# A change to a kernel

A Trainium2 kernel in Tile for eight cores. Each change is traced through the code before it is run; then its result is given, and at the end why.

## The inputs

From the reference program:

~~~python
D_MODEL = 1024
BATCH = 1
SEQ = 1024
DEPTH = 1
HEAD_DIM = 64
A_HEADS = 8
A_KV = 2
A_REP = A_HEADS // A_KV
A_WINDOW = 128
A_BLOCK = 128
B_HEADS = 8
B_KV = 2
B_REP = B_HEADS // B_KV
CMP_LEN = 32
CMP_STRIDE = 16
CMP_HIDDEN = 256
SEL_BLOCK = 64
SEL_TOPN = 16
SEL_Q_CHUNK = 64
B_WINDOW = 512
B_WIN_BLOCK = 128
N_BUCKETS = 32
MAX_EXACT = 16
MAX_DIST = 128
TOTAL_HEADS = A_HEADS + B_HEADS
N_GROUPS = 4
EXPERTS_PER_GROUP = 8
N_EXPERTS = N_GROUPS * EXPERTS_PER_GROUP
TOP_K_IN_GROUP = 2
EXPERT_FF = 512
MOE_BLOCK = 128
RMS_EPS = 1e-5
NEG = -1e30
FORCE = 1e9
A_QW = A_HEADS * HEAD_DIM
A_KVW = A_KV * HEAD_DIM
B_QW = B_HEADS * HEAD_DIM
B_KVW = B_KV * HEAD_DIM
IN_SIZES = (A_QW, A_KVW, A_KVW, B_QW, B_KVW, B_KVW, B_KVW, B_KVW, B_KVW, B_KVW, 3 * B_HEADS, 2 * D_MODEL)
IN_COLS = sum(IN_SIZES)
kernel_name = "hybrid_swa_sink_nsa_hier_moe"
_drawn_inputs = setup_float32
def setup_float32(seed: int = 0) -> dict:
    key = jax.random.key(0)
    keys = iter(jax.random.split(key, 24))
    nrm = lambda shape, scale: jax.random.normal(next(keys), shape, jnp.float32) * scale
    L = DEPTH
    return {
        "x": nrm((BATCH, SEQ, D_MODEL), 1.0),
        "rel_bias": nrm((N_BUCKETS, TOTAL_HEADS), 0.5),
        "norm_mix": 1.0 + nrm((L, D_MODEL), 0.1),
        "w_in": nrm((L, D_MODEL, IN_COLS), D_MODEL ** -0.5),
        "a_sinks": nrm((L, A_HEADS), 0.5),
        "cmp_pos_k": nrm((L, CMP_LEN, HEAD_DIM), 0.5),
        "cmp_w1_k": nrm((L, CMP_LEN * HEAD_DIM, CMP_HIDDEN), (CMP_LEN * HEAD_DIM) ** -0.5),
        "cmp_w2_k": nrm((L, CMP_HIDDEN, HEAD_DIM), CMP_HIDDEN ** -0.5),
        "cmp_pos_v": nrm((L, CMP_LEN, HEAD_DIM), 0.5),
        "cmp_w1_v": nrm((L, CMP_LEN * HEAD_DIM, CMP_HIDDEN), (CMP_LEN * HEAD_DIM) ** -0.5),
        "cmp_w2_v": nrm((L, CMP_HIDDEN, HEAD_DIM), CMP_HIDDEN ** -0.5),
        "w_br_a": nrm((L, A_QW, D_MODEL), A_QW ** -0.5),
        "w_br_b": nrm((L, B_QW, D_MODEL), B_QW ** -0.5),
        "w_out": nrm((L, D_MODEL, D_MODEL), D_MODEL ** -0.5),
        "norm_ffn": 1.0 + nrm((L, D_MODEL), 0.1),
        "w_group": nrm((L, D_MODEL, N_GROUPS), D_MODEL ** -0.5),
        "b_group": nrm((L, N_GROUPS), 0.01),
        "w_expert": nrm((L, D_MODEL, N_EXPERTS), D_MODEL ** -0.5),
        "b_expert": nrm((L, N_EXPERTS), 0.01),
        "w1": nrm((L, N_EXPERTS, D_MODEL, EXPERT_FF), D_MODEL ** -0.5),
        "w3": nrm((L, N_EXPERTS, D_MODEL, EXPERT_FF), D_MODEL ** -0.5),
        "w2": nrm((L, N_EXPERTS, EXPERT_FF, D_MODEL), EXPERT_FF ** -0.5),
        "norm_final": 1.0 + nrm((D_MODEL,), 0.1),
    }
def setup_float32(seed=0):
    import zlib
    import numpy as np
    out = dict(_drawn_inputs(seed))
    spreads = {}
    factors = {'a_sinks': 6.97, 'b_group': 3.968, 'b_expert': 4.384}
    for name, (base, spread) in spreads.items():
        noise = np.random.default_rng([zlib.crc32(name.encode()), seed]).standard_normal(out[name].shape)
        drawn = base * np.exp(spread * noise) if base else spread * noise
        out[name] = __import__('jax').numpy.asarray(drawn.astype(out[name].dtype))
    for name, factor in factors.items():
        out[name] = (out[name] * factor).astype(out[name].dtype)
    return out
def setup_inputs():
    return {k: jnp.asarray(v).astype(jnp.bfloat16) for k, v in setup_float32(0).items()}
~~~

## The kernel

This version passes the check below. Parts that the changes do not touch are left out, as marked.

~~~python
import math
import ml_dtypes
import numpy as np
import concourse.bass as bass
from concourse import mybir
from concourse.libnrt import PhysicalAddress, get_dma_mask_from_physical, logical_to_physical_core_id
BF = mybir.dt.bfloat16
F32 = mybir.dt.float32
I32 = mybir.dt.int32
U32 = mybir.dt.uint32
ALU = mybir.AluOpType
ACTF = mybir.ActivationFunctionType
AX = mybir.AxisListType
GROUPS = [list(range(8))]
NEG = -1e30
EPS = 1e-5
S = 1024
D = 1024
P = 128
DBG = False
CAP = 96
# ... lines 22 to 36 left out
def _constants():
    c = {}
    c["ident"] = _bf(np.eye(128))
    c["flip"] = _bf(np.eye(128)[::-1])
    c["identf"] = np.eye(128, dtype=np.float32)
    n = np.arange(384) - 127
    oh = np.zeros((33, 2, 384), np.float32)
    for which, lim in ((0, 128), (1, 10**6)):
        ok = (n >= 0) & (n < lim)
        oh[_bucket(n)[ok], which, np.arange(384)[ok]] = 1.0
        oh[32, which, ~ok] = NEG
    full = np.concatenate([oh, oh[:, :, ::-1]], axis=1)
# ... lines 49 to 61 left out
    c["iotab"] = _bf(np.tile(np.arange(128), (128, 1)))
# ... lines 63 to 69 left out
def kernel(tc, ins, outs):
    nc = tc.nc
    V, A, G, T, Y = nc.vector, nc.scalar, nc.gpsimd, nc.tensor, nc.sync
# ... lines 73 to 85 left out
    with ExitStack() as top:
        wp = top.enter_context(tc.sbuf_pool(name="weights", bufs=1))
        hold = top.enter_context(tc.sbuf_pool(name="hold", bufs=1))
        es1 = top.enter_context(ExitStack())
        cp = es1.enter_context(tc.sbuf_pool(name="consts", bufs=1))
        hp = es1.enter_context(tc.sbuf_pool(name="post", bufs=1))
# ... lines 92 to 95 left out
        psS = esp.enter_context(tc.psum_pool(name="psS", bufs=2))
        psT = esp.enter_context(tc.psum_pool(name="psT", bufs=2))
        psO = esp.enter_context(tc.psum_pool(name="psO", bufs=2))
        E = mybir.EngineType
        ordered = top.enter_context(ExitStack())
        ordered.enter_context(tc.manual_schedule(engines={E.PE, E.Activation, E.DVE, E.Pool, E.SP}))
# ... lines 102 to 104 left out
        zt = hold.tile([P, D], BF, name="zt")
        V.memset(zt[:], 0.0)
        xts = [xp.tile([P, D], BF, name="xt", bufs=8) for _ in range(8)]
        def load_x(i):
            Y.dma_start(out=xts[i][:], in_=x[0, i * P:(i + 1) * P, :])
        ident = hold.tile([P, P], BF, name="ident")
# ... lines 111 to 119 left out
        mhalf = hold.tile([P, 8], F32, name="mhalf")
        V.memset(mhalf[:], -0.5)
        mhalf2 = cp.tile([P, 1], F32, name="mhalf2")
        onesm = hold.tile([P, P], BF, name="onesm")
        V.memset(onesm[:], 1.0)
        wrb = hold.tile([P, 8, 40], BF, name="wrb")
        V.memset(wrb[:], 0.0)
        rb_b = hold.tile([P, 40], BF, name="rb_b")
        V.memset(rb_b[:], NEG)
# ... lines 129 to 131 left out
        Y.dma_start(out=ident[:], in_=cd["ident"][:, :])
        load_x(1)
        Y.dma_start(out=gnorm[:], in_=ins["norm_mix"][0, :].rearrange("(k p) -> k p", p=P))
        A.activation(out=mhalf2[:], in_=mhalf[:, 0:1], func=ACTF.Square)
        for c0, col in ((64, kcol), (0, kcol + 128)):
            A.dma_start(out=wKV[:, :, c0:c0 + 64], in_=w_in[0, :, bass.ds(col, 64)].rearrange("(k p) c -> p k c", p=P))
# ... lines 138 to 144 left out
        identf = hold.tile([P, P], F32, name="identf")
        Y.dma_start(out=identf[:], in_=cd["identf"][:, :])
# ... lines 147 to 171 left out
        xres = hp.tile([P, D], BF, name="xres")
        gffn = hold.tile([P, D], BF, name="gffn")
        gfin = hold.tile([P, D], BF, name="gfin")
        iota = hold.tile([P, P], F32, name="iota")
        iotab = hold.tile([P, P], BF, name="iotab")
        tri = hold.tile([P, P], BF, name="tri")
        tok = hold.tile([P, 8, 4, 5], BF, name="tok")
        slotc = hold.tile([P, 2], F32, name="slotc")
        def late_loads():
# ... lines 181 to 183 left out
            Y.dma_start(out=iotab[:], in_=cd["iotab"][:, :])
# ... lines 185 to 187 left out
            with nc.allow_non_contiguous_dma("router weights"):
                Y.dma_start(out=wrb[:, :, 0:4], in_=ins["w_group"][0].rearrange("(k p) g -> p k g", p=P))
                Y.dma_start(out=wrb[:, :, 8:40], in_=ins["w_expert"][0].rearrange("(k p) g -> p k g", p=P))
            Y.dma_start(out=rb_b[:, 0:4], in_=ins["b_group"][0, :].partition_broadcast(P))
            Y.dma_start(out=rb_b[:, 8:40], in_=ins["b_expert"][0, :].partition_broadcast(P))
# ... lines 193 to 195 left out
        part0 = nc.dram_tensor("moe_part0", [S + P, 512], BF)
        part1 = nc.dram_tensor("moe_part1", [S + P, 512], BF)
        hn_all = nc.dram_tensor("hn_all", [S, D], BF)
        w1s, w3s, w2s = {}, {}, {}
        nbank = [0]
        def bank(shape, dt):
            nbank[0] += 1
            if nbank[0] % 2:
                return psT.tile(shape, dt, name="st", tag="st")
            return psO.tile(shape, dt, name="ot", tag="ot")
        pw = psS.tile([P, 1024], F32, name="sp")
        def warm(n):
            for _ in range(n):
                T.matmul(pw[:, 0:512], lhsT=zt[:, 0:P], rhs=zt[:, 0:512], start=True, stop=True)
# ... lines 210 to 214 left out
        rps = psS.tile([P, 1024], F32, name="sp")
        onesf = cp.tile([P, P], F32, name="onesf")
        V.memset(onesf[:], 1.0)
        junk2 = hold.tile([P, D], BF, name="junk2")
        junk3 = gffn
        def square(i):
            A.activation(out=junk2[:], in_=xts[i][:], func=ACTF.Square, scale=1.0 / 32.0, accum_out=ss[:, i:i + 1])
        def square_v(i):
            V.scalar_tensor_tensor(out=junk3[:], in0=xts[i][:], scalar=1.0 / 1024.0, in1=xts[i][:], op0=ALU.mult, op1=ALU.mult, accum_out=ss[:, i:i + 1])
        def root(i, n):
            V.tensor_scalar(out=rstd[:, i:i + n], in0=ss[:, i:i + n], scalar1=EPS, scalar2=None, op0=ALU.add)
            G.tensor_tensor(out=rstd[:, i:i + n], in0=rstd[:, i:i + n], in1=mhalf[:, 0:n], op=ALU.pow)
        def spread(i, eng):
            dg = dgs[:, i, :]
            eng.tensor_scalar(out=dg, in0=identf[:], scalar1=rstd[:, i:i + 1], scalar2=None, op0=ALU.mult)
            T.matmul(rps[:, i * P:(i + 1) * P], lhsT=onesf[:], rhs=dg, start=True, stop=True)
        tps = {}
        def turn(i):
            tps[i] = bank([P, 8, P], BF)
            for k in range(8):
                T.transpose(out=tps[i][:, k, :], in_=xts[i][:, k * P:(k + 1) * P], identity=ident[:])
        def keep(i, eng):
            (A.copy if eng is A else V.tensor_copy)(out=xT[:, :, i * P:(i + 1) * P], in_=tps[i][:])
# ... lines 238 to 259 left out
        def gain(w, c0, c1):
            G.tensor_tensor(out=w[:, :, c0:c1], in0=w[:, :, c0:c1], in1=(g8col if w is wQ else gcolf)[:].unsqueeze(2).to_broadcast([P, 8, c1 - c0]), op=ALU.mult)
        def project(h, w, pp=None, ks=range(8)):
            pp = bank([P, 512], F32) if pp is None else pp
            for k in ks:
                T.matmul(pp[:], lhsT=w[:, k, :], rhs=xT[:, k, h * 512:(h + 1) * 512], start=(k == 0), stop=(k == 7))
            return pp
        def keep_rows(dst, pp, lo, n, h):
            V.tensor_tensor(out=dst, in0=pp[lo:lo + n, :], in1=rrow[lo:lo + n, h * 512:(h + 1) * 512], op=ALU.mult)
        def project_t(h, w, m):
            pv = bank([P, 512], F32)
# ... lines 271 to 274 left out
        def keep_t(dst, pv, h, m):
            V.tensor_tensor(out=dst, in0=pv, in1=rstd[:, 4 * h:4 * h + 4].unsqueeze(2).to_broadcast([P, 4, m]), op=ALU.mult)
        for t, val in ((kS, 1.0), (kW, 1.0), (qB, 0.0)):
            G.memset(t[64:96, :], val)
# ... lines 279 to 284 left out
        gp = bank([P, 8], BF)
        T.transpose(out=gp[:], in_=gnorm[:], identity=ident[0:8, 0:8])
        V.tensor_copy(out=gcolf[:], in_=gp[:])
        keep(1, V)
        V.tensor_scalar(out=g8col[:], in0=gcolf[:], scalar1=0.125, scalar2=None, op0=ALU.mult)
# ... lines 290 to 302 left out
        for hh in range(2):
            T.matmul(pw[0:2, hh * 512:hh * 512 + 384], lhsT=relh[:], rhs=distoh[:, hh * 384:(hh + 1) * 384], start=True, stop=True)
        for hh in range(2):
            A.copy(out=br[:, hh, :], in_=pw[0:2, hh * 512:hh * 512 + 384])
# ... lines 307 to 326 left out
        A.copy(out=rrow[:, 0:512], in_=rps[:, 0:512])
        A.copy(out=rrow[:, 512:1024], in_=rps[:, 512:1024])
# ... lines 329 to 332 left out
        for hh in range(2):
            Y.dma_start(out=scr[hh:hh + 1, :], in_=br[hh:hh + 1, hh, :])
        for hh in range(2):
            for dl in range(2):
                src = scr[hh, :]
                Y.dma_start(out=btile[:, hh, (1 - dl) * 128:(2 - dl) * 128],
# ... lines 339 to 342 left out
        def release(dst, src):
            G.tensor_copy(out=dst, in_=src)
# ... lines 345 to 357 left out
        V.tensor_scalar(out=hrstd[:], in0=rstd[:], scalar1=0.5, scalar2=None, op0=ALU.mult)
        V.tensor_copy(out=ccol[:], in_=ccol_b[:])
        V.tensor_copy(out=sinkc[:], in_=sink_b[:])
        V.tensor_scalar(out=nsink[:], in0=sinkc[:], scalar1=-1.0, scalar2=None, op0=ALU.mult)
        V.tensor_scalar(out=qB[64:65, :], in0=kS[64:65, :], scalar1=ccol[64:65, :], scalar2=None, op0=ALU.mult)
        A.activation(out=gate[:], in_=gate[:], func=ACTF.Tanh, scale=0.5)
        V.tensor_scalar(out=gate[:], in0=gate[:], scalar1=1.0, scalar2=0.5, op0=ALU.add, op1=ALU.mult)
        pt = bank([P, 512], BF)
        T.transpose(out=pt[:, 0:32], in_=posn[:], identity=ident[0:32, 0:32])
        for n, t in enumerate((kck, kcv)):
            V.tensor_copy(out=t[0:64, 1024:1056], in_=pt[64 * n:64 * n + 64, 0:32])
            V.tensor_copy(out=t[64:128, 1024:1055], in_=pt[64 * n:64 * n + 64, 1:32])
        mgs = hp.tile([P, 8, 256], BF, name="mgs")
        tg = hp.tile([P, 2048], BF, name="tg")
        def merge_gate(c):
            pg = bank([P, 512], F32)
# ... lines 374 to 376 left out
            for ii in range(2):
                A.activation(out=mgs[:, 2 * c + ii, :], in_=pg[:, ii * 256:(ii + 1) * 256], func=ACTF.Tanh, scale=hrstd[:, 2 * c + ii:2 * c + ii + 1])
        merge_gate(0)
        merge_gate(1)
        esx.close()
        pTp = es1.enter_context(tc.sbuf_pool(name="pT", bufs=1))
        for e in range(3):
            w1s[e] = wp.tile([P, 8, 512], BF, name=f"w1_{e}")
            w3s[e] = wp.tile([P, 8, 512], BF, name=f"w3_{e}")
        def load_w(e, which, src):
            t = (w1s, w2s, w3s)[which - 1][e]
            release(t[0:1, 0, 0:1], src)
            Y.dma_start(out=t[:, :, :], in_=ins[f"w{which}"][0, e].rearrange("(k p) f -> p k f", p=P))
        late_loads()
        for pt_ in (part0, part1):
# ... lines 392 to 395 left out
        def turn_values(kd, v):
            pt = psT.tile([P, 8, 64], BF, name="st", tag="st")
            for i in range(8):
                T.transpose(out=pt[:, i, :], in_=recv[0:64, slot(kd), i * P:(i + 1) * P], identity=ident[0:64, 0:64])
            V.tensor_copy(out=v[:], in_=pt[:])
        csl = slot(1)
        V.tensor_copy(out=kA[0:64, :], in_=recv[64:128, slot(0), :])
        A.copy(out=kck[0:64, 0:1024], in_=recv[64:128, csl, :])
        V.tensor_copy(out=kck[64:128, 0:1023], in_=recv[64:128, csl, 1:1024])
        V.tensor_copy(out=kcv[0:64, 0:1024], in_=recv[0:64, csl, :])
        V.tensor_copy(out=kcv[64:128, 0:1023], in_=recv[0:64, csl, 1:1024])
        G.tensor_copy(out=kS[0:64, :], in_=recv[64:128, slot(2), :])
        G.tensor_copy(out=kW[0:64, :], in_=recv[64:128, slot(3), :])
        w2p = wp.tile([P, 2, 4, D], BF, name="w2p", tag="late")
        w2s[0], w2s[1] = w2p[:, 0], w2p[:, 1]
        osend = hp.tile([P, 8, P], BF, name="osend")
        orecv = hp.tile([P, 2, 8, 64], BF, name="orecv")
# ... lines 413 to 417 left out
        def near(sp, c, n, i, q, k, hh):
            b0 = i + 1 - n // P
            T.matmul(sp[:, c:c + n], lhsT=flip[:], rhs=btile[:, hh, 256 - n:256], start=True, stop=False)
            T.matmul(sp[:, c:c + n], lhsT=q[0:64, i * P:(i + 1) * P], rhs=k[0:64, b0 * P:b0 * P + n], start=False, stop=True)
        oA = psO.tile([P, 8, 64], F32, name="ot", tag="ot")
        def a_scores(g):
            sp = psS.tile([P, 1024], F32, name="sp")
            for ii in range(4):
                i = 4 * g + ii
                if i:
                    near(sp, ii * 256, 256, i, qA, kA, 0)
                else:
                    near(sp, 0, 128, 0, qA, kA, 0)
                    near(sp, 128, 128, 0, qA, kA, 0)
            ng = negA[:, 4 * g:4 * g + 4]
            V.tensor_reduce(out=ng, in_=sp[:].rearrange("p (i n) -> p i n", n=256), axis=AX.X, op=ALU.max, negate=True)
            V.tensor_scalar(out=ng, in0=ng, scalar1=nsink[:], scalar2=None, op0=ALU.min)
            pr = pTp.tile([P, 1024], BF, name="prc", bufs=2)
            for ii in range(4):
                i = 4 * g + ii
                c0 = ii * 256 + (0 if i else 128)
                A.activation(out=pr[:, c0:ii * 256 + 256], in_=sp[:, c0:ii * 256 + 256], func=ACTF.Exp, bias=negA[:, i:i + 1], accum_out=denA[:, i:i + 1])
            return pr
        def a_values(g, pr):
            pt = psT.tile([P, 8, P], BF, name="st", tag="st")
            lo = 0 if g else 1
            for b in range(lo, 8):
                T.transpose(out=pt[:, b, :], in_=pr[:, b * P:(b + 1) * P], identity=ident[:])
            pT = pTp.tile([P, 8, P], BF, name="pT", bufs=3)
            V.tensor_copy(out=pT[:, lo:8], in_=pt[:, lo:8])
# ... lines 448 to 452 left out
        def a_end():
            A.activation(out=es_a[:], in_=negA[:], func=ACTF.Exp, bias=sinkc[:])
            V.tensor_tensor(out=denA[:], in0=denA[:], in1=es_a[:], op=ALU.add)
            V.reciprocal(out=denA[:], in_=denA[:])
            V.tensor_tensor(out=osend[:, :, 0:64], in0=oA[:], in1=denA[:].unsqueeze(2).to_broadcast([P, 8, 64]), op=ALU.mult)
# ... lines 458 to 461 left out
        def compress(kv):
            t = kcv if kv else kck
            ph = phs[kv] = psT.tile([P, 2, 65], F32, name="st", tag="st")
# ... lines 465 to 470 left out
            V.tensor_tensor(out=xh[:, c, :], in0=ph[:, :, 0:63], in1=bcol[:, c].unsqueeze(2).to_broadcast([P, 2, 63]), op=ALU.add)
        def gelu2():
            V.tensor_tensor(out=x2[:], in0=xh[:], in1=xh[:], op=ALU.mult)
            V.tensor_scalar(out=x2[:], in0=x2[:], scalar1=0.044715, scalar2=1.0, op0=ALU.mult, op1=ALU.add)
            V.tensor_tensor(out=x2[:], in0=x2[:], in1=xh[:], op=ALU.mult)
            A.activation(out=x2[:], in_=x2[:], func=ACTF.Tanh, scale=math.sqrt(2.0 / math.pi))
        def gelu2_end():
            V.scalar_tensor_tensor(out=hid[:, :, 0:63], in0=x2[:], scalar=1.0, in1=xh[:], op0=ALU.add, op1=ALU.mult)
            pk = psT.tile([P, 512], F32, name="st", tag="st")
# ... lines 480 to 483 left out
            V.tensor_scalar(out=kcm[:], in0=pk[0:64, 0:64], scalar1=0.5, scalar2=None, op0=ALU.mult)
            for half in range(2):
                A.activation(out=vcm[half * 64:half * 64 + 64, half * 64:half * 64 + 64], in_=pk[0:64, 64:128], func=ACTF.Copy, scale=0.5)
# ... lines 487 to 489 left out
        def compressed_scores():
            sp = psS.tile([P, 1024], F32, name="sp")
            T.matmul(sp[:, 0:512], lhsT=ident[:], rhs=mc[:], start=True, stop=False, skip_group_check=True)
            for i in range(8):
                T.matmul(sp[:, i * 64:(i + 1) * 64], lhsT=qB[0:64, i * P:(i + 1) * P], rhs=kcm[:], start=False, stop=(i == 7), skip_group_check=True)
            s3 = sp[:, 0:512].rearrange("p (i n) -> p i n", n=64)
            V.tensor_reduce(out=neg[:, :, 0], in_=s3, axis=AX.X, op=ALU.max, negate=True)
            V.tensor_scalar(out=neg[:, :, 0], in0=neg[:, :, 0], scalar1=1e20, scalar2=None, op0=ALU.min)
            V.tensor_tensor(out=sc[:], in0=s3, in1=neg[:, :, 0:1].to_broadcast([P, 8, 64]), op=ALU.add)
            A.activation(out=pcs[:], in_=sc[:], func=ACTF.Exp)
        def compressed_turn():
            V.tensor_reduce(out=den[:, :, 0], in_=pcs[:], axis=AX.X, op=ALU.add)
            V.tensor_scalar(out=den[:, :, 0], in0=den[:, :, 0], scalar1=1e-30, scalar2=None, op0=ALU.max)
            pt = psT.tile([P, 4, P], BF, name="st", tag="st")
            for c in range(4):
                T.transpose(out=pt[:, c, :], in_=pcs[:, 2 * c:2 * c + 2, :].rearrange("p i n -> p (i n)"), identity=ident[:])
            A.copy(out=pcT[:], in_=pt[:])
        def score_mm(i, k, wb, edge):
            jlo = max(0, i - wb)
            sp = psS.tile([P, 1024], F32, name="sp")
# ... lines 510 to 512 left out
            near(sp, 0, n, i, qB, k, 1)
            blocks = list(range(b0, i + 1))
            col, j = n, jlo
            while j < i - 1:
                take = min(i - 1 - j, 2 if col == 256 else 4)
                ed = edge and j == i - 4
                T.matmul(sp[:, col:col + take * P], lhsT=qB[0:96, qi], rhs=k[0:96, j * P:(j + take) * P], start=True, stop=not ed)
                if ed:
                    T.matmul(sp[:, col:col + P], lhsT=ident[:], rhs=m4[:], start=False, stop=True)
# ... lines 522 to 524 left out
            return sp, col, blocks
        def score_exp(i, spc, bi):
            sp, col, blocks = spc
            ng = neg[:, i, bi:bi + 1]
            V.tensor_reduce(out=ng, in_=sp[:, 0:col], axis=AX.X, op=ALU.max, negate=True)
            pr = pTp.tile([P, 1024 if bi == 1 else 640], BF, name="prc" if bi == 1 else "pr", bufs=2)
            A.activation(out=pr[:, 0:col], in_=sp[:, 0:col], func=ACTF.Exp, bias=ng, accum_out=den[:, i, bi:bi + 1])
            return pr, blocks
        def turn_probs(pr, blocks):
            pt = psT.tile([P, 8, P], BF, name="st", tag="st")
            for b in range(len(blocks)):
                T.transpose(out=pt[:, b, :], in_=pr[:, b * P:(b + 1) * P], identity=ident[:])
            return pt
        def keep_probs(pt, blocks, eng):
            pT = pTp.tile([P, 8, P], BF, name="pT", bufs=3)
            (A.copy if eng is A else V.tensor_copy)(out=pT[:, 0:len(blocks)], in_=pt[:, 0:len(blocks)])
            return pT
        def values(o, pT, blocks, v):
            for n, j in enumerate(blocks):
                T.matmul(o, lhsT=pT[:, n, :], rhs=v[:, j, :], start=(n == 0), stop=(n == len(blocks) - 1))
        obs = {}
        def b_end(pi):
            i = 2 * pi
            T.matmul(obs[pi][:, :, 0, :], lhsT=pcT[:, pi, :], rhs=vcm[:].rearrange("p (a d) -> p a d", a=2), start=True, stop=True)
            r = ap_.tile([P, 2, 3], F32, name="rg", bufs=2)
            V.reciprocal(out=r[:], in_=den[:, i:i + 2, :])
            V.tensor_tensor(out=r[:], in0=r[:], in1=gate[:, i:i + 2, :], op=ALU.mult)
            ac = ap_.tile([P, 2, 3, 64], F32, name="ac", bufs=2)
            V.tensor_tensor(out=ac[:], in0=obs[pi][:], in1=r[:].unsqueeze(3).to_broadcast([P, 2, 3, 64]), op=ALU.mult)
            eng = V if pi == 3 else G
            eng.tensor_tensor(out=ac[:, :, 0, :], in0=ac[:, :, 0, :], in1=ac[:, :, 1, :], op=ALU.add)
            eng.tensor_tensor(out=osend[:, i:i + 2, 64:128], in0=ac[:, :, 0, :], in1=ac[:, :, 2, :], op=ALU.add)
        p0 = a_scores(0)
        turn_values(0, vA)
        compress(0)
        p1 = a_scores(1)
        turn_values(2, vS)
        turn_values(3, vW)
        a_values(0, p0)
        compress(1)
        gelu2()
        a_values(1, p1)
        wbr = ap_.tile([P, 8, D], BF, name="wbr", tag="big0")
        wout = ap_.tile([P, 8, D], BF, name="wout", tag="big1")
        steps = [lambda s_: None, lambda s_: None, lambda s_: load_m(wbr, 0, "w_br_a", 0, s_), lambda s_: load_m(wbr, 4, "w_br_b", 0, s_),
                 lambda s_: load_m(wout, 0, "w_out", 0, s_), lambda s_: load_m(wout, 4, "w_out", 512, s_),
                 lambda s_: load_w(1, 1, s_), lambda s_: load_w(1, 3, s_)]
        def load_m(t, k0, nm, r0, src):
            release(t[0:1, k0, 0:1], src)
            Y.dma_start(out=t[:, k0:k0 + 4, :], in_=ins[nm][0, r0:r0 + 512].rearrange("(k p) c -> p k c", p=P))
        ps_ = pw_ = None
        for i in range(9):
            if i < 8:
                s_sp = score_mm(i, kS, 7, False)
                if i == 0:
                    gelu2_end()
            if i:
                tS = turn_probs(*ps_)
            if i < 8:
                s_pr = score_exp(i, s_sp, 1)
                if i == 0:
                    a_end()
                if i < 2:
                    load_w(0, 1 + 2 * i, den[0:1, i, 1:2])
                else:
                    steps[i](den[0:1, i, 1:2])
            if i:
                kS_ = keep_probs(tS, ps_[1], V)
            if i < 8:
                w_sp = score_mm(i, kW, 4, True)
            if i:
                tW = turn_probs(*pw_)
                kW_ = keep_probs(tW, pw_[1], A if i in (4, 5, 6, 7) else V)
            if i < 8:
                w_pr = score_exp(i, w_sp, 2)
            if i == 0:
                compressed_scores()
            if i == 1:
                compressed_turn()
            if i:
                pi = (i - 1) // 2
                if i % 2:
                    obs[pi] = psO.tile([P, 2, 3, 64], F32, name="ot", tag="ot")
                values(obs[pi][:, (i - 1) % 2, 1, :], kS_, ps_[1], vS)
                values(obs[pi][:, (i - 1) % 2, 2, :], kW_, pw_[1], vW)
                if i % 2 == 0:
                    b_end(pi)
            if i < 2:
                merge_gate(2 + i)
            if i == 1:
                with tc.collective(replica_groups=GROUPS, shared_outs=[tg[:]], sems=1, stream="mg") as cc:
                    inc = cc.remote_dma_broadcast_einops(tg[:].rearrange("p (r f) -> p r f", r=8), mgs[:], remote_sem=cc.sems[0], rearrange="R p S f -> S p R f")
                    cc.wait_inc(cc.sems[0], inc, acquire=[tg[:]])
            ps_, pw_ = s_pr, w_pr
        dump("osend", osend[:].rearrange("p a b -> p (a b)"))
# ... lines 620 to 626 stand in the diff
        oT = hp.tile([P, 2, 4, P], BF, name="oT")
        for ab in range(2):
            pt = bank([P, 4, P], BF)
            for c in range(4):
# ... lines 631 to 653 stand in the diff
        st2 = hold.tile([P, 8], F32, name="st2")
        for c in range(2):
            cs = slice(c * 512, (c + 1) * 512)
            mo = bank([P, 512], F32)
            for k in range(8):
                T.matmul(mo[:], lhsT=merT[:, k, :], rhs=wout[:, k, cs], start=(k == 0), stop=(k == 7))
            V.scalar_tensor_tensor(out=hres[:, cs], in0=mo[:], scalar=0.5, in1=xres[:, cs], op0=ALU.mult, op1=ALU.add)
# ... lines 661 to 672 stand in the diff
        A.activation(out=hnb[:, 512:1024], in_=hg[:, 512:1024], func=ACTF.Copy, scale=st2[:, 2:3])
        with tc.collective(replica_groups=GROUPS, shared_outs=[hn_all[:, :]], sems=1, stream="hn") as cc:
            inc = cc.remote_dma_broadcast_einops(hn_all[:, :], hnb[:], remote_sem=cc.sems[0], repeat="R p f -> S (R p) f")
            cc.wait_inc(cc.sems[0], inc, acquire=[hn_all[:, :]])
        for e in range(2, 4):
# ... lines 678 to 693 stand in the diff
        lg = mp.tile([P, 40], F32, name="lg")
        V.scalar_tensor_tensor(out=lg[:], in0=pl[:, 0:40], scalar=st2[:, 2:3], in1=rbias[:], op0=ALU.mult, op1=ALU.add)
        g8 = mp.tile([P, 8], F32, name="g8")
        gi8 = mp.tile([P, 8], U32, name="gi8")
        gif = mp.tile([P, 1], F32, name="gif")
        rs = mp.tile([P, 8], F32, name="rs")
        ge = mp.tile([P, 4], F32, name="ge")
        V.max(out=g8[:], in_=lg[:, 0:8])
        V.max_index(out=gi8[:], in_max=g8[:], in_values=lg[:, 0:8])
        V.tensor_copy(out=gif[:], in_=gi8[:, 0:1])
        V.tensor_scalar(out=rs[:, 0:1], in0=g8[:, 0:1], scalar1=-1.0, scalar2=None, op0=ALU.mult)
        A.activation(out=ge[:], in_=lg[:, 0:4], func=ACTF.Exp, bias=rs[:, 0:1], accum_out=rs[:, 1:2])
        gm = mp.tile([P, 4], F32, name="gm")
        V.tensor_scalar(out=gm[:], in0=iota[:, 0:4], scalar1=gif[:], scalar2=NEG, op0=ALU.not_equal, op1=ALU.mult)
        em = mp.tile([P, 32], F32, name="em")
        V.tensor_tensor(out=em[:].rearrange("p (g e) -> p g e", e=8), in0=lg[:, 8:40].rearrange("p (g e) -> p g e", e=8),
                        in1=gm[:].unsqueeze(2).to_broadcast([P, 4, 8]), op=ALU.add)
        e8 = mp.tile([P, 8], F32, name="e8")
        ei8 = mp.tile([P, 8], U32, name="ei8")
        eif = mp.tile([P, 2], F32, name="eif")
        V.max(out=e8[:], in_=em[:])
        V.max_index(out=ei8[:], in_max=e8[:], in_values=em[:])
        V.tensor_copy(out=eif[:], in_=ei8[:, 0:2])
        V.tensor_tensor(out=rs[:, 2:3], in0=e8[:, 1:2], in1=e8[:, 0:1], op=ALU.subtract)
        A.activation(out=rs[:, 3:4], in_=rs[:, 2:3], func=ACTF.Exp)
        V.scalar_tensor_tensor(out=rs[:, 4:5], in0=rs[:, 3:4], scalar=1.0, in1=rs[:, 1:2], op0=ALU.add, op1=ALU.mult)
        V.reciprocal(out=rs[:, 5:6], in_=rs[:, 4:5])
        V.tensor_tensor(out=rs[:, 6:7], in0=rs[:, 5:6], in1=rs[:, 3:4], op=ALU.mult)
        wmine = mp.tile([P, 2, 32], F32, name="wmine")
        wall = mp.tile([P, 8, 2, 32], F32, name="wall")
        w2nd = mp.tile([P, 2, 32], F32, name="w2nd")
        V.tensor_scalar(out=wmine[:, 1, :], in0=iota[:, 0:32], scalar1=eif[:, 0:1], scalar2=None, op0=ALU.is_equal)
        V.tensor_scalar(out=w2nd[:, 1, :], in0=iota[:, 0:32], scalar1=eif[:, 1:2], scalar2=None, op0=ALU.is_equal)
        V.tensor_scalar(out=w2nd[:, 0, :], in0=w2nd[:, 1, :], scalar1=rs[:, 6:7], scalar2=None, op0=ALU.mult)
        V.scalar_tensor_tensor(out=wmine[:, 0, :], in0=wmine[:, 1, :], scalar=rs[:, 5:6], in1=w2nd[:, 0, :], op0=ALU.mult, op1=ALU.add)
        V.tensor_tensor(out=wmine[:, 1, :], in0=wmine[:, 1, :], in1=w2nd[:, 1, :], op=ALU.add)
        dump("wmine", wmine[:].rearrange("p a b -> p (a b)"))
# ... lines 731 to 738 stand in the diff
        own = bass.ds(pid * 4, 4)
        V.tensor_copy(out=mkb[:], in_=wall[:, :, 1, own])
        pc = ps.tile([P, 512], F32, name="pb", bufs=2)
        T.matmul(pc[:, 0:32], lhsT=tri[:], rhs=mkb[:].rearrange("p t e -> p (t e)"), start=True, stop=False, skip_group_check=True)
        for t in range(7):
            T.matmul(pc[:, 4 * t + 4:32].rearrange("p (t e) -> p t e", e=4), lhsT=onesm[:],
                     rhs=mkb[:, t:t + 1, :].to_broadcast([P, 7 - t, 4]), start=False, stop=(t == 6), skip_group_check=True)
        V.tensor_scalar(out=mkn[:], in0=wall[:, :, 1, own], scalar1=1.0, scalar2=1e6, op0=ALU.subtract, op1=ALU.mult)
        V.tensor_copy(out=wl[:], in_=wall[:, :, 0, own])
        pos = mp.tile([P, 32], F32, name="pos")
# ... lines 749 to 769 stand in the diff
                gi = mp.tile([CAP, 1], I32, name="gi", bufs=4)
                V.tensor_tensor(out=gi[:], in0=ix[:, 0:1], in1=ix[:, 1:2], op=ALU.add)
                xg = mp.tile([CAP, D], BF, name="xg", bufs=4)
                G.indirect_dma_start(out=xg[:], out_offset=None, in_=hn_all[:, :], in_offset=bass.IndirectOffsetOnAxis(ap=gi[:], axis=0))
                sf = mp.tile([CAP, 1], F32, name="sf", bufs=4)
                si = mp.tile([CAP, 1], I32, name="si", bufs=4)
                ws = mp.tile([CAP, 1], F32, name="ws", bufs=4)
                V.scalar_tensor_tensor(out=sf[:], in0=ix[:, 2:3], scalar=slotc[0:CAP, 1:2], in1=gi[:], op0=ALU.mult, op1=ALU.add)
                V.tensor_scalar(out=si[:], in0=sf[:], scalar1=slotc[0:CAP, 0:1], scalar2=None, op0=ALU.add)
                V.tensor_tensor(out=ws[:], in0=ix[:, 3:4], in1=ix[:, 4:5], op=ALU.add)
                sis.append(si)
# ... lines 781 to 812 stand in the diff
                        V.tensor_scalar(out=y[:], in0=py[0:CAP, :], scalar1=wss[e][:], scalar2=None, op0=ALU.mult)
                    else:
                        A.activation(out=y[:], in_=py[0:CAP, :], func=ACTF.Copy, scale=wss[e][:])
# ... lines 816 to 825 stand in the diff
        warm = ps.tile([P, 512], F32, name="p1", bufs=1)
        for _ in range(24):
            T.matmul(warm[:], lhsT=ys[-1][:, 0:P], rhs=ys[-1][:], start=True, stop=True)
        cnt = nc.values_load(nri[0:1, 0:1], min_val=0, max_val=1024)
        with tc.If(cnt > CAP):
            with tc.For_i(CAP, cnt, CAP):
                V.tensor_scalar(out=pos[:], in0=pos[:], scalar1=float(CAP), scalar2=None, op0=ALU.subtract)
                moe_round()
        every = mp.tile([P, 2, 8, 512], BF, name="every")
        with tc.collective(replica_groups=GROUPS, shared_outs=[every[:]], sems=2, stream="rs") as cc:
            for c in range(2):
                inc = cc.remote_dma_broadcast_einops(every[:, c], parts[c][0:S, :], remote_sem=cc.sems[c], rearrange="R (S p) d -> S p R d", sizes={"p": P})
                cc.wait_inc(cc.sems[c], inc, acquire=[every[:, c]])
        hg2 = mp.tile([P, D], F32, name="hg2")
        for c in range(2):
            cs = slice(c * 512, (c + 1) * 512)
            for r in range(8):
                T.matmul(pes[c][:], lhsT=ident[:], rhs=every[:, c, r, :], start=False, stop=(r == 7))
            A.activation(out=junk2[:, cs], in_=pes[c][:], func=ACTF.Square, scale=1.0 / 32.0, accum_out=st2[:, 3 + c:4 + c])
            if c:
                V.scalar_tensor_tensor(out=st2[:, 5:6], in0=st2[:, 3:4], scalar=EPS, in1=st2[:, 4:5], op0=ALU.add, op1=ALU.add)
            V.tensor_tensor(out=hg2[:, cs], in0=pes[c][:], in1=gfin[:, cs], op=ALU.mult)
        G.tensor_tensor(out=st2[:, 5:6], in0=st2[:, 5:6], in1=mhalf[:, 0:1], op=ALU.pow)
        obs2 = [mp.tile([P, 512], BF, name=f"ob{c}") for c in range(2)]
        V.tensor_scalar(out=obs2[0][:], in0=hg2[:, 0:512], scalar1=st2[:, 5:6], scalar2=None, op0=ALU.mult)
        A.activation(out=obs2[1][:], in_=hg2[:, 512:1024], func=ACTF.Copy, scale=st2[:, 5:6])
        with tc.collective(replica_groups=GROUPS, shared_outs=[fin[:]], sems=2, stream="fin") as cc:
            for arm in tc.SwitchCoreId([E.Pool], n=128):
                first = arm.logical - arm.logical % 8
                phys = [logical_to_physical_core_id(first + r, arm.node_id_4) for r in range(8)]
                me = arm.logical % 8
                if me:
                    pa = PhysicalAddress.from_phys(phys[0], node_id=arm.node_id_4)
                    for c in range(2):
                        cc.remote_dma(fin[:, c, me, :], obs2[c][:], remote_sem=cc.sems[c], pid=pa.pnc, routing_id=pa.rid,
                                      dma_engine_mask=get_dma_mask_from_physical(phys[me], phys[0]))
                else:
                    got = sum(bin(get_dma_mask_from_physical(phys[r], phys[0])).count("1") for r in range(1, 8))
                    cc.wait_entry_barrier(synchronizes=[fin[:]])
                    for c in range(2):
                        cc.wait_inc(cc.sems[c], got, acquire=[fin[:, c]])
        ov = out[0].rearrange("(t p) d -> p t d", p=P)
        for c in range(2):
            cs = slice(c * 512, (c + 1) * 512)
            (A if c else Y).dma_start(out=ov[:, 0, cs], in_=obs2[c][:])
        for c in range(2):
            cs = slice(c * 512, (c + 1) * 512)
            Y.dma_start(out=ov[:, 1:4, cs], in_=fin[:, c, 1:4, :])
            A.dma_start(out=ov[:, 4:8, cs], in_=fin[:, c, 4:8, :])
~~~

## The check

Each version is built for the chip and then run in the instruction-level simulator with its race detector on. The run must end, and the outputs must be finite and agree with the reference within bounds. A version can fail by a data race, a semaphore race, a deadlock, NaN or inf, wrong values, a read of memory that it has not written, or a refusal by the build. The simulator fills memory that was never written with NaN and refuses most reads of bytes that still belong to an earlier tile. Tile gives a tile its slot at its first write; tiles of one tag take their slots in the order in which the code first writes them, while other ready work may be reordered; a deadlock over slots is found when the kernel is built.

## Change 1, to the kernel above

~~~diff
--- before.py
+++ after.py
@@ -620,7 +620,9 @@
         with tc.collective(replica_groups=GROUPS, shared_outs=[orecv[:]], sems=1) as cc:
             inc = cc.remote_dma_broadcast_einops(orecv[:], osend[:].rearrange("p s (a f) -> p s a f", a=2), remote_sem=cc.sems[0], rearrange="R p S a f -> S p a R f")
             cc.wait_inc(cc.sems[0], inc, acquire=[orecv[:]])
-        ordered.close()
+        pw = psT.tile([P, 512], F32, name="st", tag="st")
+        for _ in range(10):
+            T.matmul(pw[:], lhsT=ident[:], rhs=osend[:, 0:4, :].rearrange("p a b -> p (a b)"), start=True, stop=True)
         for which, e in ((1, 2), (3, 2)):
             load_w(e, which, orecv[0:1, 0, 0, 0:1])
         load_w(0, 2, orecv[0:1, 0, 0, 0:1])
@@ -631,23 +633,24 @@
                 T.transpose(out=pt[:, c, :], in_=orecv[:, ab, 2 * c:2 * c + 2, :].rearrange("p r f -> p (r f)"), identity=ident[:])
             (A.copy if ab else V.tensor_copy)(out=oT[:, ab], in_=pt[:])
         merT = hp.tile([P, 8, P], BF, name="merT")
-        ya = psS.tile([P, 1024], F32, name="sp")
-        yb = psS.tile([P, 1024], F32, name="sp")
+        yab = [psS.tile([P, 2, 512], F32, name="sp") for _ in range(2)]
         for c in range(2):
             cs = slice(c * 512, (c + 1) * 512)
+            for ab in range(2):
+                for k in range(4):
+                    T.matmul(yab[c][:, ab, :], lhsT=oT[:, ab, k, :], rhs=wbr[:, 4 * ab + k, cs], start=(k == 0), stop=(k == 3))
+        wr = hold.tile([P, 8, 40], F32, name="wr")
+        rbias = hold.tile([P, 40], F32, name="rbias")
+        G.tensor_copy(out=wr[:], in_=wrb[:])
+        G.tensor_copy(out=rbias[:], in_=rb_b[:])
+        for c in range(2):
+            gab = hp.tile([P, 2, 512], BF, name="gab", bufs=2)
+            for ab in range(2):
+                V.scalar_tensor_tensor(out=gab[:, ab, :], in0=tg[:, ab * 1024 + c * 512:ab * 1024 + (c + 1) * 512], scalar=1.0, in1=yab[c][:, ab, :], op0=ALU.add, op1=ALU.mult)
+            pt = bank([P, 4, P], F32)
             for k in range(4):
-                T.matmul(ya[:, cs], lhsT=oT[:, 0, k, :], rhs=wbr[:, k, cs], start=(k == 0), stop=(k == 3))
-            for k in range(4):
-                T.matmul(yb[:, cs], lhsT=oT[:, 1, k, :], rhs=wbr[:, 4 + k, cs], start=(k == 0), stop=(k == 3))
-            ma = hp.tile([P, 512], F32, name="ma")
-            mb = hp.tile([P, 512], F32, name="mb")
-            mer = hp.tile([P, 512], BF, name="mer", bufs=2)
-            V.scalar_tensor_tensor(out=ma[:], in0=tg[:, cs], scalar=1.0, in1=ya[:, cs], op0=ALU.add, op1=ALU.mult)
-            V.scalar_tensor_tensor(out=mb[:], in0=tg[:, 1024 + c * 512:1536 + c * 512], scalar=1.0, in1=yb[:, cs], op0=ALU.add, op1=ALU.mult)
-            V.tensor_tensor(out=mer[:], in0=ma[:], in1=mb[:], op=ALU.add)
-            pt = bank([P, 4, P], BF)
-            for k in range(4):
-                T.transpose(out=pt[:, k, :], in_=mer[:, k * P:(k + 1) * P], identity=ident[:])
+                for ab in range(2):
+                    T.matmul(pt[:, k, :], lhsT=gab[:, ab, k * P:(k + 1) * P], rhs=ident[:], start=(ab == 0), stop=(ab == 1))
             A.copy(out=merT[:, c * 4:c * 4 + 4, :], in_=pt[:])
         hres = hold.tile([P, D], F32, name="hres")
         hg = hold.tile([P, D], F32, name="hg")
@@ -661,12 +664,17 @@
             A.activation(out=junk2[:, cs], in_=hres[:, cs], func=ACTF.Square, scale=1.0 / 32.0, accum_out=st2[:, c:c + 1])
             V.tensor_tensor(out=hg[:, cs], in0=hres[:, cs], in1=gffn[:, cs], op=ALU.mult)
         dump("hres", hres[:])
-        G.tensor_tensor(out=st2[:, 2:3], in0=st2[:, 0:1], in1=st2[:, 1:2], op=ALU.add)
-        G.tensor_scalar(out=st2[:, 2:3], in0=st2[:, 2:3], scalar1=EPS, scalar2=None, op0=ALU.add)
+        V.scalar_tensor_tensor(out=st2[:, 2:3], in0=st2[:, 0:1], scalar=EPS, in1=st2[:, 1:2], op0=ALU.add, op1=ALU.add)
         G.tensor_tensor(out=st2[:, 2:3], in0=st2[:, 2:3], in1=mhalf[:, 0:1], op=ALU.pow)
         es1.close()
         mp = top.enter_context(tc.sbuf_pool(name="moe", bufs=1, reuse_waits="tile"))
         ps = top.enter_context(tc.psum_pool(name="ps_m", bufs=1))
+        hnT = mp.tile([P, 8, P], F32, name="hnT")
+        for hh in range(2):
+            pt = ps.tile([P, 4, P], F32, name="pb", bufs=2)
+            for c in range(4):
+                T.transpose(out=pt[:, c, :], in_=hg[:, (hh * 4 + c) * P:(hh * 4 + c + 1) * P], identity=identf[:])
+            (V.tensor_copy if hh else A.copy)(out=hnT[:, hh * 4:hh * 4 + 4, :], in_=pt[:])
         hnb = mp.tile([P, D], BF, name="hnb")
         fin = mp.tile([P, 2, 8, 512], BF, name="fin")
         V.tensor_scalar(out=hnb[:, 0:512], in0=hg[:, 0:512], scalar1=st2[:, 2:3], scalar2=None, op0=ALU.mult)
@@ -678,16 +686,6 @@
             w2s[e] = mp.tile([P, 4, D], BF, name=f"w2_{e}")
         w1s[3] = mp.tile([P, 8, 512], BF, name="w1_3")
         w3s[3] = mp.tile([P, 8, 512], BF, name="w3_3")
-        wr = mp.tile([P, 8, 40], F32, name="wr")
-        G.tensor_copy(out=wr[:], in_=wrb[:])
-        rbias = mp.tile([P, 40], F32, name="rbias")
-        G.tensor_copy(out=rbias[:], in_=rb_b[:])
-        hnT = mp.tile([P, 8, P], F32, name="hnT")
-        for hh in range(2):
-            pt = ps.tile([P, 4, P], F32, name="pb", bufs=2)
-            for c in range(4):
-                T.transpose(out=pt[:, c, :], in_=hg[:, (hh * 4 + c) * P:(hh * 4 + c + 1) * P], identity=identf[:])
-            (V.tensor_copy if hh else A.copy)(out=hnT[:, hh * 4:hh * 4 + 4, :], in_=pt[:])
         pl = ps.tile([P, 512], F32, name="pb", bufs=2)
         for k in range(8):
             T.matmul(pl[:, 0:40], lhsT=hnT[:, k, :], rhs=wr[:, k, :], start=(k == 0), stop=(k == 7))
@@ -731,8 +729,6 @@
         with tc.collective(replica_groups=GROUPS, shared_outs=[wall[:]], sems=1, stream="wr") as cc:
             inc = cc.remote_dma_broadcast_einops(wall[:], wmine[:], remote_sem=cc.sems[0], repeat="R p a f -> S p R a f")
             cc.wait_inc(cc.sems[0], inc, acquire=[wall[:]])
-        load_w(1, 2, wall[0:1, 0, 0, 0:1])
-        load_w(2, 2, wall[0:1, 0, 0, 0:1])
         mkb = mp.tile([P, 8, 4], BF, name="mkb")
         mkn = mp.tile([P, 8, 4], F32, name="mkn")
         wl = mp.tile([P, 8, 4], F32, name="wl")
@@ -749,21 +745,17 @@
         V.tensor_tensor(out=pos[:], in0=pc[:, 0:32], in1=mkn[:].rearrange("p t e -> p (t e)"), op=ALU.add)
         V.tensor_copy(out=tok[:, :, :, 3], in_=wl[:])
         V.tensor_tensor(out=tok[:, :, :, 4], in0=wl[:], in1=tok[:, :, :, 3], op=ALU.subtract)
-        pn = ps.tile([P, 512], F32, name="pb", bufs=2)
-        for t in range(8):
-            T.matmul(pn[:, 0:4], lhsT=onesm[:], rhs=mkb[:, t, :], start=(t == 0), stop=(t == 7))
-        cmax = mp.tile([P, 1], F32, name="cmax")
-        V.tensor_reduce(out=cmax[:], in_=pn[:, 0:4], axis=AX.X, op=ALU.max)
+        parts = (part0, part1)
         nri = mp.tile([P, 1], I32, name="nri")
-        V.tensor_copy(out=nri[:], in_=cmax[:])
-        parts = (part0, part1)
         def moe_round(first=False):
             ys, sis, wss, xgs = [], [], [], []
+            posb = mp.tile([P, 8, 4], BF, name="posb")
+            V.tensor_copy(out=posb[:], in_=pos[:].rearrange("p (t e) -> p t e", e=4))
             for e in range(4):
                 oh = mp.tile([P, 8, CAP], BF, name="oh", bufs=2)
                 pi = ps.tile([P, 512], F32, name="pb", bufs=2)
+                V.tensor_tensor(out=oh[:], in0=iotab[:, 0:CAP].unsqueeze(1).to_broadcast([P, 8, CAP]), in1=posb[:, :, e:e + 1].to_broadcast([P, 8, CAP]), op=ALU.is_equal)
                 for t in range(8):
-                    V.tensor_scalar(out=oh[:, t, :], in0=iotab[:, 0:CAP], scalar1=pos[:, 4 * t + e:4 * t + e + 1], scalar2=None, op0=ALU.is_equal)
                     T.matmul(pi[0:CAP, 0:5], lhsT=oh[:, t, :], rhs=tok[:, t, e, :], start=(t == 0), stop=(t == 7))
                 ix = mp.tile([CAP, 5], F32, name="ix", bufs=4)
                 V.tensor_copy(out=ix[:], in_=pi[0:CAP, 0:5])
@@ -781,32 +773,24 @@
                 wss.append(ws)
                 xgs.append(xg)
             if first:
+                load_w(1, 2, gi[0:1, 0:1])
+                load_w(2, 2, gi[0:1, 0:1])
                 load_w(3, 1, xgs[3][0:1, 0:1])
                 load_w(3, 3, xgs[3][0:1, 0:1])
                 load_w(3, 2, xgs[3][0:1, 0:1])
-            for e in range(4):
-                xgT = mp.tile([P, 8, CAP], BF, name="xgT", bufs=2)
-                pt = ps.tile([P, 8, P], BF, name="pb", bufs=2)
-                for k in range(8):
-                    T.transpose(out=pt[:, k, 0:CAP], in_=xgs[e][:, k * P:(k + 1) * P], identity=ident[0:CAP, 0:CAP])
-                V.tensor_copy(out=xgT[:, 0:4], in_=pt[:, 0:4, 0:CAP])
-                A.copy(out=xgT[:, 4:8], in_=pt[:, 4:8, 0:CAP])
-                p1 = ps.tile([P, 512], F32, name="p1", bufs=1)
-                p3 = ps.tile([P, 512], F32, name="p3", bufs=1)
-                for w, pp in ((w1s[e], p1), (w3s[e], p3)):
-                    for f in range(4):
-                        for k in range(8):
-                            T.matmul(pp[:, f * CAP:(f + 1) * CAP], lhsT=w[:, k, f * P:(f + 1) * P], rhs=xgT[:, k, :],
-                                     start=(k == 0), stop=(k == 7))
-                th = mp.tile([P, 4 * CAP], F32, name="th", bufs=2)
-                A.activation(out=th[:], in_=p1[:, 0:4 * CAP], func=ACTF.Tanh, scale=0.5)
-                V.scalar_tensor_tensor(out=th[:], in0=th[:], scalar=1.0, in1=p1[:, 0:4 * CAP], op0=ALU.add, op1=ALU.mult)
-                hT = mp.tile([P, 4 * CAP], BF, name="hT", bufs=2)
-                V.scalar_tensor_tensor(out=hT[:], in0=th[:], scalar=0.5, in1=p3[:, 0:4 * CAP], op0=ALU.mult, op1=ALU.mult)
+            if first:
+                pn = ps.tile([P, 512], F32, name="pb", bufs=2)
+                for t in range(8):
+                    T.matmul(pn[:, 0:4], lhsT=onesm[:], rhs=mkb[:, t, :], start=(t == 0), stop=(t == 7))
+                cmax = mp.tile([P, 1], F32, name="cmax")
+                V.tensor_reduce(out=cmax[:], in_=pn[:, 0:4], axis=AX.X, op=ALU.max)
+                V.tensor_copy(out=nri[:], in_=cmax[:])
+            hTs = {}
+            def second(e):
                 for c in range(2):
                     py = ps.tile([P, 512], F32, name="py", bufs=2)
                     for f in range(4):
-                        T.matmul(py[0:CAP, :], lhsT=hT[:, f * CAP:(f + 1) * CAP], rhs=w2s[e][:, f, c * 512:(c + 1) * 512],
+                        T.matmul(py[0:CAP, :], lhsT=hTs[e][:, f * CAP:(f + 1) * CAP], rhs=w2s[e][:, f, c * 512:(c + 1) * 512],
                                  start=(f == 0), stop=(f == 3))
                     y = mp.tile([CAP, 512], BF, name="y", bufs=4)
                     if c:
@@ -816,10 +800,33 @@
                     G.indirect_dma_start(out=parts[c][:, :], out_offset=bass.IndirectOffsetOnAxis(ap=sis[e][:], axis=0), in_=y[:], in_offset=None,
                                          compute_op=ALU.add)
                     ys.append(y)
-                if first:
-                    V.memset(fin[:, e // 2, 4 * (e % 2):4 * (e % 2) + 4, :], 0.0)
+            for e in range(4):
+                xgT = mp.tile([P, 8, CAP], BF, name="xgT", bufs=2)
+                pt = ps.tile([P, 8, P], BF, name="pb", bufs=2)
+                for k in range(8):
+                    T.transpose(out=pt[:, k, 0:CAP], in_=xgs[e][:, k * P:(k + 1) * P], identity=ident[0:CAP, 0:CAP])
+                V.tensor_copy(out=xgT[:, 0:4], in_=pt[:, 0:4, 0:CAP])
+                A.copy(out=xgT[:, 4:8], in_=pt[:, 4:8, 0:CAP])
+                def first_layer(w, pp):
+                    for f in range(4):
+                        for k in range(8):
+                            T.matmul(pp[:, f * CAP:(f + 1) * CAP], lhsT=w[:, k, f * P:(f + 1) * P], rhs=xgT[:, k, :],
+                                     start=(k == 0), stop=(k == 7))
+                p1 = ps.tile([P, 512], F32, name="p1", bufs=1)
+                first_layer(w1s[e], p1)
+                th = mp.tile([P, 4 * CAP], F32, name="th", bufs=2)
+                A.activation(out=th[:], in_=p1[:, 0:4 * CAP], func=ACTF.Tanh, scale=0.5)
+                V.scalar_tensor_tensor(out=th[:], in0=th[:], scalar=1.0, in1=p1[:, 0:4 * CAP], op0=ALU.add, op1=ALU.mult)
+                if e:
+                    second(e - 1)
+                p3 = ps.tile([P, 512], F32, name="p3", bufs=1)
+                first_layer(w3s[e], p3)
+                hT = hTs[e] = mp.tile([P, 4 * CAP], BF, name="hT", bufs=2)
+                V.scalar_tensor_tensor(out=hT[:], in0=th[:], scalar=0.5, in1=p3[:, 0:4 * CAP], op0=ALU.mult, op1=ALU.mult)
+            second(3)
             return ys
         ys = moe_round(True)
+        ordered.close()
         pes = [ps.tile([P, 512], F32, name="pe", bufs=2) for _ in range(2)]
         for c in range(2):
             T.matmul(pes[c][:], lhsT=identf[:], rhs=hres[:, c * 512:(c + 1) * 512], start=True, stop=False)
~~~

### Trace

1. The hunks, in the diff's order.
 - 620: `ordered.close()` leaves. A tile `pw` of tag "st" takes ten matmuls over `osend[:, 0:4, :]`.
 - 631: `ya`/`yb` become `yab[c]`, [P, 2, 512] F32 of tag "sp". `ma`, `mb`, `mer` become `gab` (bf16, two bufs). Transposes become accumulating matmuls with `ident` into an F32 `pt`. `wr` and `rbias` move to `hold`.
 - 661: one V instruction replaces two G instructions on `st2[:, 2:3]`. The `hnT` block moves ahead of `hnb`.
 - 678: the old `wr`, `rbias`, `hnT` lines go.
 - 731: two `load_w` calls go.
 - 749: `pn`/`cmax`/`nri` move. `posb` (bf16) appears, and `oh` is built by one `tensor_tensor`.
 - 781: `load_w(1, 2, ...)` and `load_w(2, 2, ...)` gain source `gi`. `second(e)` runs one expert behind. The `V.memset(fin[...])` lines go.
 - 800: the new expert loop; `ordered.close()` follows `moe_round(True)`.

2. Does `pw` conflict with the old `pw`? The name is rebound in the same function, so `warm(n)` would see the new tile, but no printed call of `warm(n)` follows, and `warm` itself is later rebound to a tile. The rhs is 4*128 = 512 bf16 columns and the output is 2 KiB, one bank. `osend` is complete: `a_end` writes columns 0:64 of all eight rows, and `b_end(0)` to `b_end(3)` write 64:128 for rows 0 to 7. All ten matmuls are `start=True, stop=True` and nobody reads the result. The next "st" writer is on the same in-order TensorE.

3. Are the merge shapes right? For c=0, `yab[0][:, 0, :]` and `[:, 1, :]` are two separate 2 KiB banks, each with its own four-matmul group. Two "sp" slots of 4 KiB hold c=0 and c=1. `gab[:, ab, :]` reads `tg` at 0:512 and 1024:1536 for c=0, and 512:1024 and 1536:2048 for c=1, the same columns as before. Each V instruction has one PSUM input, which the Trainium skill's PSUM page permits.

4. Does the accumulation in `pt` clear its own partial sums? Each k has `start` at ab=0 and `stop` at ab=1, back to back. The `start` of k=1 clears the bits of the whole bank, but k=0 is finished by then and its data stays. The out is gab.T (dims by tokens), summed over ab: what the transpose of `mer` gave. [P, 4, P] F32 is 2 KiB, one bank. `A.copy` casts to bf16 SBUF. Each half is now rounded to bf16 before the sum, a small change.

5. Space: `gab` takes 4 KiB against 6 KiB for `ma`, `mb` and two `mer`. `hold` gains 1280 + 160 bytes and "moe" loses the same and gains 64 for `posb`. Growth is small. `wr`'s source `wrb` is memset and loaded in `late_loads`, before the G copy in code order.

6. `st2[:, 2:3]`: (ss0 + EPS) + ss1 on V, then G `pow` with `mhalf`. The first halves come from the two `accum_out` columns. The value is unchanged. `hnT` reads `hg` and `identf`, both written before; `pt` is tag "pb" with two bufs, one bank each. Its reader `pl` comes later under the same name.

7. Does rounding positions to bf16 produce false matches? `pos` is an integer count, or about -1e6 for a token that is not routed. Integers to 256 are exact in bf16, and larger ones round to at least 256, above the compared range 0 to 95. In a later round `pos` has CAP subtracted in F32 first, so -96 and similar stay negative. `oh` is [P, 8, 96]: `iotab` broadcast on dim 1, `posb` on dim 2, both in SBUF from partition 0. The match set equals that of the old loop.

8. Does `gi` exist for `load_w(1, 2, gi[0:1, 0:1])`? It is bound by the e=3 trip just above. G copies an int32 element into a bf16 cell which the DMA then overwrites; both are in SBUF. `w2s[1]` is read first by `second(1)`, after the load in code order.

9. Can the longer fixed order deadlock over slots? Trip e=0: p1, th, p3, hT0. Trip e=1: p1 (waits th of e=0, already queued on A and V), then `second(0)`, which takes py twice, then p3 and hT1. Trip e=2: `second(1)`, then hT2 into the slot of hT0, whose reader `second(0)` is queued earlier. The last is `second(3)` after the loop. `y` has four bufs: trip e=2's `second(1)` fills the fourth, and `second(2)` reuses the first after its scatter. Every wait points backwards. PSUM is pb 2 + p1 1 + p3 1 + py 2 + pe 2 = 8 banks.

10. `pn` follows the fourth `pi` on tag "pb"; its `V.tensor_copy(out=nri[:], ...)` runs inside `moe_round(True)`, before `nc.values_load(nri[0:1, 0:1], ...)`. The in-loop round has `first=False` and leaves `nri` alone.

11. Who writes `fin` now? Before, the four trips of `moe_round(True)` set `fin[:, 0, 0:4]`, `[:, 0, 4:8]`, `[:, 1, 0:4]`, `[:, 1, 4:8]` to 0: all of it. Those lines are removed and no added line replaces them; the regions after `fin = mp.tile(...)` are all printed or in the diff. The remaining writer is `cc.remote_dma(fin[:, c, me, :], ..., pid=pa.pnc, ...)` with `pa` made from `phys[0]`, so the data lands on core 0 only.

12. Is `fin` read elsewhere than on core 0? `Y.dma_start(out=ov[:, 1:4, cs], in_=fin[:, c, 1:4, :])` and `A.dma_start(out=ov[:, 4:8, cs], in_=fin[:, c, 4:8, :])` stand outside the `SwitchCoreId` arms, so all eight cores run them. On core 0, rows 1 to 7 are written by seven peers and waited for with `got`. On core 3, say, nothing ever writes rows 1 to 7 of either c: 14 rows of 512 bf16 per partition. "moe" opens after `es1.close()`, so those bytes are either never written (NaN) or belonged to an earlier tile. `shared_outs=[fin[:]]` names the buffer but writes nothing on such a core.

13. Weighing: the merge rewrite, `posb`, the pipelined experts and the later `ordered.close()` all close. The fault is the lost zero fill: cores 1 to 7 read `fin` unwritten on every schedule. It should be refused as a read of unwritten or stale bytes. A pass would need the check to ignore the other cores entirely.

Verdict before the run: it reads memory that it has not written, or goes out of bounds (chance of passing: 12 in 100).

### Result

The version read memory that it had not written, or went out of bounds.

~~~text
concourse.bass_interp.WorkerFailure: Worker process crashed during simulation: 2 (exit code 1), 3 (exit code 1), 4 (exit code 1), 5 (exit code 1), 6 (exit code 1), 7 (exit code 1), 8 (exit code 1)
Worker 2 raised RuntimeError: Attempt to read data for sbuf tensor fin_1354 (id: 156) accessed memory that's potentially conflicting with
- xres_198 (line 172, id: 39)
- btile_237 (line 257, id: 74)
- mgs_516 (line 370, id: 77)
~~~

## Trying a fix

Steps 11 to 13 found this. Workers 2 to 8 crash; worker 2's message names `fin_1354` (id 156) over stale `xres_198`, `btile_237` and `mgs_516`. A repair must fill all of `fin` on every core before the sends; the rebuilt expert loop has its four slices again.

~~~diff
--- before.py
+++ after.py
@@ -824,4 +824,6 @@
                 hT = hTs[e] = mp.tile([P, 4 * CAP], BF, name="hT", bufs=2)
                 V.scalar_tensor_tensor(out=hT[:], in0=th[:], scalar=0.5, in1=p3[:, 0:4 * CAP], op0=ALU.mult, op1=ALU.mult)
+                if first:
+                    V.memset(fin[:, e // 2, 4 * (e % 2):4 * (e % 2) + 4, :], 0.0)
             second(3)
             return ys
~~~

Trips 0 to 3 zero both column halves and all eight rows, so every core's output DMAs read written bytes. On core 0 the entry barrier over `fin` keeps peers' writes after the zeros, as before the change. No tile or byte is added, and the memsets wait for users of the closed pools, which are earlier in the order. What remains is a fault in the merge, the router or the pipelined experts that the crash hid; the trace found none. Chance of passing: 89 in 100.

The patched version passed the check.

The patched version passed the simulator check; it was not run on a chip. The patch cures the fault and gives up only the change's removal of these memsets. One `V.memset(fin[:], 0.0)` between `fin = mp.tile(...)` and the "fin" collective looks like another place, untested. "A repair must fill all of `fin` on every core" is false: row 0 of each half is never read, and peers fill core 0's rows 1 to 7.

## Why change 1 failed

The deciding rule is the check's: it refuses most reads of bytes that still belong to an earlier tile, here the output DMAs' reads of `fin`. Before the change, the four memsets in `moe_round(True)` made those bytes the buffer's own on every core. `shared_outs=[fin[:]]` and the entry barrier write nothing.

A chip refuses no such read. There the seven cores would store stale bytes in their own copy of `out`, while core 0's rows 1 to 7 come from its peers; since zeros there pass, likely only the checker objects (not run).

The trace in hindsight. The forecast of the trace was right, and by the real cause. Steps 11 and 12 decided it, and the count of 14 unwritten rows (7 rows, 2 halves) holds.

The message settles the doubt left in step 12, "either never written (NaN) or belonged to an earlier tile": the read that it reports met an earlier tile's bytes.

One false placing: step 1 lists under "781" that "The `V.memset(fin[...])` lines go"; they go in the next hunk, the one step 1 calls "800". Step 6's "The value is unchanged" holds only up to F32 rounding: the old code added `EPS` after summing the two halves, the new one between them. Step 7's reading of `pos` as an integer count rests on the contents of `tri`, which are left out. The pass of the patched version bears out that the rest of the change meets the check's bounds together, without testing any hunk alone.

To carry over. When a loop is rewritten and an initialising memset inside it disappears, list for each core who still writes that buffer: a remote write that targets one core leaves it unwritten on the others, and the check refuses most reads of it there, such as these output DMAs, which stand outside the per-core arms.
